# A change to a kernel

A Trainium2 kernel in raw Bass. Each change is traced through the code before it is run; then its result is given, and at the end why.

## The inputs

From the reference program:

~~~python
D_MODEL = 1024
BATCH = 1
SEQ = 1024
DEPTH = 1
DEC_BATCH = 8
DEC_SEQ = 1
PAST_LEN = 8192
PAGE_SIZE = 128
MIX_W = D_MODEL // 2
CHUNK = 128
A_GROUPS = 4
CONV_B = 3
POOL_WINDOWS = (2, 4, 8, 16)
POOL_CTX = 15
CONV_D = 31
N_BRANCH = 4
N_GROUPS_MOE = 4
EXPERTS_PER_GROUP = 8
N_EXPERTS = N_GROUPS_MOE * EXPERTS_PER_GROUP
TOP_K = 2
D_EXPERT = D_MODEL // 4
MOE_BLOCK = 128
EPS = 1e-6
D_IN = 2 * MIX_W + 3 * MIX_W + MIX_W + 2 * MIX_W + N_BRANCH * D_MODEL
SPLITS = (MIX_W, 2 * MIX_W, 3 * MIX_W, 4 * MIX_W, 5 * MIX_W, 6 * MIX_W, 7 * MIX_W, 8 * MIX_W)
kernel_name = 'hybrid_gmlp_conv_pool_conformer_hmoe_step'
~~~

The reference program's inputs, by name, type and shape:

~~~text
x_prompt: float32 [1, 1024, 1024]
x_sample: float32 [8, 1, 1024]
state_conv_b: float32 [1, 8, 2, 512]
state_pool: float32 [1, 8, 15, 512]
state_conv_d: float32 [1, 8, 30, 512]
c_prompt: float32 [1, 1024]
c_sample: float32 [8, 1024]
w_mod: float32 [1, 1024, 6144]
b_mod: float32 [1, 6144]
norm1_g: float32 [1, 1024]
norm2_g: float32 [1, 1024]
w_in: float32 [1, 1024, 8192]
a_ln_g: float32 [1, 512]
a_ln_b: float32 [1, 512]
a_ws: float32 [1, 4, 128, 128]
a_bs: float32 [1, 4, 128]
conv_b_w: float32 [1, 3, 512]
pool_w: float32 [1, 4, 128, 128]
pool_scale: float32 [1, 512]
conv_d_w: float32 [1, 31, 512]
conv_d_b: float32 [1, 512]
d_ln_g: float32 [1, 512]
d_ln_b: float32 [1, 512]
w_branch: float32 [1, 4, 512, 1024]
w_out: float32 [1, 1024, 1024]
w_rg: float32 [1, 1024, 4]
b_rg: float32 [1, 4]
w_re: float32 [1, 1024, 32]
b_re: float32 [1, 32]
w_eg: float32 [1, 32, 1024, 256]
w_eu: float32 [1, 32, 1024, 256]
w_ed: float32 [1, 32, 256, 1024]
final_g: float32 [1024]
~~~

## The kernel

This version passes the check below. Parts that the changes do not touch are left out, as marked.

~~~python
from contextlib import ExitStack
import numpy as np
import concourse.bass as bass
from concourse import mybir
F32 = mybir.dt.float32
F32R = mybir.dt.float32r
I32 = mybir.dt.int32
U32 = mybir.dt.uint32
ALU = mybir.AluOpType
ACT = mybir.ActivationFunctionType
AXX = mybir.AxisListType.X
P = 128
D = 1024
KD = D // P
LP = 1024
NS = 8
T = LP + NS
# ... lines 18 to 20 left out
KW = W // P
NV = 1 + NS
CD = 31
PC = 15
EPS = 1e-6
SLAB = 2 * D
TILES = LP // P + 1
NE = 32
NG = 4
FE = 256
BLOCKS = 50
MIN_BLOCKS = 18
NPAIR = 24
GUW = KD * 2 * FE
YB = 6
EW = GUW + 2 * D
GLW = CD - 1 + T
SW = T + 32
MIX_PAIRS = {"D": 4, "A": 2, "B": 6, "C": 2}
N_GROUPS = 2 * (sum(MIX_PAIRS.values()) + 4 * KD)
# ... lines 41 to 44 left out
def columns():
    at, where = 0, {}
# ... lines 47 to 51 left out
        where[name] = (at, at + n)
        at += n
    return where, at
COLS, SMALL = columns()
LOADED = COLS["modT"][0]
def early_columns():
    at, where = 0, {}
    for name, n in (("wv", KD * W), ("st_d", KW * NS * (CD - 1)), ("st_p", KW * NS * PC), ("alg", W),
                    ("alb", W), ("aws", KW * P), ("abs", KW * P), ("vs", W)):
        where[name] = (at, at + n)
# ... lines 62 to 67 left out
R3W = 535 + KD * 36
class Steps:
    def __init__(self, eng, sem):
        self.eng, self.sem, self.n = eng, sem, 0
    def link(self, ins):
        ins.then_inc(self.sem, 1)
        self.n = self.n + 1
        self.eng.wait_ge(self.sem, self.n)
# ... lines 76 to 78 left out
    def done(self, turns):
        self.n = self.base + turns * self.per
def evacuated(q):
    n = (6 if q % 2 == 0 else 4) + q // 2
    if q >= Q0["C"]:
        n += 1 + min(2, (q - Q0["C"]) // 2)
    return n
def build(nc, A, O):
    ctx = ExitStack()
# ... lines 88 to 145 stand in the diff
            return sm[:, a:b]
# ... lines 147 to 152 stand in the diff
        modT = c("modT").rearrange("p (n v) -> p n v", n=16)
        mod_rows = [S[:, at:at + 512] for at in (SW, SW + 512, 2 * SW + 512)]
        xT = G[:, 0:KD * T].rearrange("p (k t) -> p k t", k=KD)
        gl = G[:, 0:KW * GLW].rearrange("p (c t) -> p c t", c=KW)
        dc = G[:, KW * GLW:].rearrange("p (c t) -> p c t", c=KW)
        vn = G[:, KW * GLW:KW * GLW + 8 * W].rearrange("p (n c) -> p n c", n=8)
        mm = m[:, :].rearrange("p (k t) -> p k t", k=KD)
        yh = y_hi[:, :].rearrange("p (c t) -> p c t", c=KW)
        yl = y_lo[:, :].rearrange("p (c t) -> p c t", c=KW)
        yh3 = y_hi[:, :].rearrange("p (c a t) -> p c a t", c=KW, a=NT)
# ... lines 163 to 184 left out
        def sbf(n, off=0, width=T):
            return S[:, n * SW + off:n * SW + off + width]
# ... lines 187 to 194 left out
        zeros_ready, y_zero = sem("zeros_ready"), sem("y_zero")
# ... lines 196 to 222 left out
        hi_done = sem("hi_done")
        lo_done = sem("lo_done")
        grp = sem("grp")
        evac = [sem("evac0"), sem("evac1")]
# ... lines 227 to 239 left out
        ln_lo = sem("ln_lo")
        dve_step = sem("dve_step")
        stored = sem("stored")
        tails_b = sem("tails_b")
# ... lines 244 to 251 stand in the diff
        o_prod = sem("o_prod")
        o_read = sem("o_read")
        x1_done = sem("x1_done")
        x1_out = [sem("x1_out0"), sem("x1_out1")]
# ... lines 256 to 283 left out
        y1_in = [sem("y1_in%d" % j) for j in range(YB)]
        y2_in = [sem("y2_in%d" % j) for j in range(YB)]
        x1_in = [sem("x1_in%d" % j) for j in range(YB)]
# ... lines 287 to 290 left out
        out_st = [sem("out_st%d" % j) for j in range(YB)]
# ... lines 292 to 297 left out
        def tile_rows(t):
            return (t * P, P) if t < TILES - 1 else (LP, NS)
        def r(name):
            a, b = R3[name] if name in R3 else None
            return r3[:, a:b]
        def send(sp, t):
            at, n = tile_rows(t)
            sp.wait_ge(c_done, t + 1)
            sp.dma_start(O["y"][at:at + n, :], x1[0:n, t % YB, :]).then_inc(out_st[t % YB], 16)
        def load_x1(sp, t):
            at, n = tile_rows(t)
            sp.dma_start(x1[0:n, t % YB, :], x1d[at:at + n, :]).then_inc(x1_in[t % YB], 16)
        def load_rows(sp, dst, dst_s, vec, done):
# ... lines 311 to 318 stand in the diff
        @block.sync
        def _(sp):
            sp.dma_start(sm[:, 0:LOADED], A["small"]).then_inc(small_in, 16)
            def load_slab(j):
                sp.dma_start(slab[j], A["w_mod"][j]).then_inc(slab_in[j if j < 8 else j % 4], 16)
            sp.dma_start(xT, A["xT"]).then_inc(x_in, 16)
            for j in range(8):
                load_slab(j)
                if j == 6:
                    sp.dma_start(mod_const[:, :, :], A["mod_const"].rearrange("p (s n) -> p s n", s=4)).then_inc(const_in, 16)
            rawf = raw[:, :, :].rearrange("p a n -> p (a n)")
            sp.dma_start(m[:, 0:KD * W], A["early"][:, 0:KD * W]).then_inc(wv_in, 16)
            sp.dma_start(m[:, KD * W:EARLY_LOADED], A["early"][:, KD * W:]).then_inc(early_in, 16)
            sp.dma_start(rawf, A["w_mix"][0]).then_inc(raw_in, 16)
# ... lines 333 to 341 left out
            sp.dma_start(O["keep_b"], A["state_b"][:, 1:2, :]).then_inc(stored, 16)
            sp.dma_start(O["keep_p"], A["state_p"][:, 1:PC, :]).then_inc(stored, 16)
            sp.dma_start(O["keep_d"], A["state_d"][:, 1:CD - 1, :]).then_inc(stored, 16)
            pair, gpair = 0, 0
            for name in ("D", "A", "gA", "B", "gB", "C", "gC", "gD"):
                n = MIX_PAIRS.get(name, KD)
                src, at = (A["w_mix"], pair) if name in MIX_PAIRS else (A["w_gate"], gpair)
                q0 = Q0[name]
                width = src.shape[2]
                with sp.Fori(1 if name == "D" else 0, n) as i:
                    sp.wait_ge(hi_done, q0 + 2 * i)
                    sp.wait_ge(lo_done, q0 + 2 * i)
                    sp.dma_start(rawf[:, 0:width], src[bass.ds(at + i, 1)].rearrange("o p n -> (o p) n")
                                 ).then_inc(raw_in, 16)
                    if name not in MIX_PAIRS:
                        for a in range(2):
                            sp.dma_start(yd[bass.ds((i + (MIN_BLOCKS + gpair)) * P, P), a * 512:(a + 1) * 512],
                                         zeros[:, :]).then_inc(y_zero, 16)
# ... lines 360 to 363 left out
                if name == "D":
# ... lines 365 to 368 left out
                    sp.dma_start(O["v_s"], e("vs")[0:NS, :]).then_inc(stored, 16)
                if name == "gA":
                    sp.wait_ge(evac[0], evacuated(8))
                    sp.dma_start(O["tail_d"], gl[:, :, LP:LP + CD - 1 + NS]).then_inc(stored, 16)
            sp.wait_ge(tails_b, 1)
# ... lines 374 to 405 stand in the diff
                at, n = tile_rows(t)
                sp.wait_ge(x1_done, t + 1)
                sp.dma_start(x1d[at:at + n, :], xt[0:n, t % 2, :]).then_inc(x1_out[t % 2], 16)
                sp.wait_ge(h2_done, t + 1)
                sp.dma_start(h2d[at:at + n, :], h2[0:n, t % 2, :]).then_inc(h2_out[t % 2], 16)
                if t + 2 < TILES:
                    sp.wait_ge(x1_out[t % 2], 16 * (t // 2 + 1))
                    n2 = tile_rows(t + 2)[1]
                    sp.dma_start(xt[0:n2, t % 2, :], A["x_tok"][(t + 2) * P:(t + 2) * P + n2, :]
                                 ).then_inc(xt_in[t % 2], 16)
# ... lines 416 to 421 left out
            rest = sp.value_load(block_e[0:1, BLOCKS:BLOCKS + 1], min_val=0, max_val=NPAIR - 1)
            def load_experts(i, s, wait):
                ex = sp.value_load(block_e[0:1, bass.ds(2 * i + s, 1)], min_val=0, max_val=NE - 1)
                if wait:
                    sp.wait_ge(gu_prod, 2 * i + s - 1)
                sp.dma_start(we[:, s, 0:GUW], A["w_exp"][bass.ds(ex, 1), :, 0:GUW].rearrange("o p n -> (o p) n")
                             ).then_inc(we_in[s], 16)
                if wait:
                    sp.wait_ge(y_prod, 2 * i + s - 1)
                sp.dma_start(we[:, s, GUW:], A["w_exp"][bass.ds(ex, 1), :, GUW:].rearrange("o p n -> (o p) n")
# ... lines 432 to 442 stand in the diff
            for t in range(TILES):
                send(sp, t)
                if t >= 1 and t + YB - 1 < TILES:
                    sp.wait_ge(out_st[t - 1], 16)
                    load_x1(sp, t + YB - 1)
            for j in range(YB):
                sp.wait_ge(out_st[j], 16 * (2 if j + YB < TILES else 1))
            sp.wait_ge(stored, 16 * 7)
        @block.tensor
        def _(pe):
# ... lines 453 to 471 left out
            for t in range(TILES):
                at, n = tile_rows(t)
# ... lines 474 to 488 left out
            def group(q, s, before, rh, rl, nk):
                pe.wait_ge(hi_done, q + 1)
                pe.wait_ge(lo_done, q + 1)
# ... lines 492 to 512 left out
            for g in range(KW):
# ... lines 514 to 519 left out
                pe.wait_ge(evac[s], evacuated(q))
# ... lines 521 to 533 left out
            def ln_sums(which):
                pe.wait_ge(evac[which], evacuated(Q0["C"] + which) - 1)
# ... lines 536 to 544 left out
            for ch in range(KW):
# ... lines 546 to 552 left out
                group(q, ch % 2, evacuated(q), h3h, h3l, KD)
            pool_mix(2)
            group(Q0["gC"], 0, evacuated(Q0["gC"]), h3h, h3l, KD)
            pool_mix(3)
            pe.wait_ge(y_done, 3 * KW)
# ... lines 558 to 568 stand in the diff
                if t < 2:
                    pe.wait_ge(evac[t], evacuated(N_GROUPS - 2 + t) + 1)
# ... lines 571 to 577 stand in the diff
                mmi.then_inc(o_prod, 1)
            def turn_h2(t):
                at, n = tile_rows(t)
                pe.wait_ge(h2_done, t + 1)
                if t:
                    pe.wait_ge(h2T_done, t)
                for k in range(KD):
                    mmi = pe.transpose(ps[:, 4 + k // 4, (k % 4) * P:(k % 4) * P + n],
                                       h2[0:n, t % 2, k * P:(k + 1) * P], ident[0:n, 0:n])
                mmi.then_inc(h2_turned, 1)
            def logits(t):
                at, n = tile_rows(t)
# ... lines 590 to 595 stand in the diff
                mmi.then_inc(logit_prod, 1)
            for t in range(TILES + 2):
                if t < TILES:
                    project(t)
# ... lines 600 to 613 left out
            def turn(i, s, first=False):
# ... lines 615 to 662 left out
        def _(act):
            act.wait_ge(x_in, 16)
            act.wait_ge(small_in, 16)
            for k in range(KD):
                if k >= 2:
                    act.wait_ge(sq_added, max(1, k - 2))
                act.activation(sbf(k % 2), xT[:, k, :], ACT.Square).then_inc(sq_ready, 1)
            act.wait_ge(rstd_in, 1)
            act.activation(sbf(0), sbf(0), ACT.Sqrt).then_inc(rstd_ready, 1)
            act.wait_ge(h_f32, 1)
            act.activation(h_hi[:, :, LP:T], h_f[:, :, LP:T], ACT.Copy).then_inc(h_hi_done, 1)
            for k in range(KD):
                act.activation(h_hi[:, k, 0:LP], xT[:, k, 0:LP], ACT.Identity, bias=modT[:, k, 0:1],
                               scale=modT[:, 8 + k, 0:1]).then_inc(h_hi_done, 1)
                if k in (2, 5):
                    half = slice((k // 3) * KD * W // 2, (k // 3 + 1) * KD * W // 2)
                    act.wait_ge(wv_in, 16)
                    act.activation(y_hi[:, half], e("wv")[:, half], ACT.Copy).then_inc(wv_hi, 1)
            def split_hi(pr, s, wait=True):
                act.wait_ge(raw_in, 16 * (pr + 1))
                if wait:
                    act.wait_ge(grp, 2 * pr + s - 1)
                act.activation(w_hi[:, s, :, :].rearrange("p k n -> p (k n)"), raw[:, s, :], ACT.Copy
                               ).then_inc(hi_done, 1)
# ... lines 687 to 702 left out
            with act.Fori(0, 4) as i:
                split_hi(i + 1, 0)
                act.wait_ge(grp, 2 * i + 2)
                act.wait_ge(evac[0], evacuated(0) + i)
                act.activation(three(sbf(0)), pset(1), ACT.Sigmoid).then_inc(evac[1], 1)
                split_hi(i + 1, 1)
            for g in range(KW):
                q, s = Q0["A"] + g, g % 2
                act.wait_ge(grp, q + 1)
                if g < 2:
                    act.wait_ge(evac[0], evacuated(6) + 1)
                else:
                    act.wait_ge(y_done, g - 1)
                act.activation(smp[:, s, :], ps[:, 3 * s, 400:400 + NS], ACT.Identity, bias=c("bs00")[:, g:g + 1],
# ... lines 717 to 722 stand in the diff
                    act.wait_ge(grp, q0 + 2 * i + 1)
                    act.wait_ge(evac[1], evacuated(q0 + 1) + i)
                    act.activation(three(sbf(0)), pset(0), ACT.Sigmoid).then_inc(evac[0], 1)
                    if more:
                        split_hi(q0 // 2 + i + 1, 0)
# ... lines 728 to 737 stand in the diff
                act.wait_ge(grp, q + 1)
                if j % 3 == 0:
                    act.wait_ge(evac[(q - 2) % 2] if j else evac[1], evacuated(q - 2) + 1 if j else evacuated(q - 1) + 1)
                    act.activation(three(sbf(0)), pset(s), ACT.Copy).then_inc(evac[s], 1)
# ... lines 742 to 746 left out
            for ch in range(KW):
# ... lines 748 to 751 left out
                act.wait_ge(grp, q + 1)
# ... lines 753 to 756 left out
                act.activation(three(sbf(0, PC)), pset(s), ACT.Copy).then_inc(evac[s], 1)
# ... lines 758 to 762 left out
            gates("gC")
            act.wait_ge(ln_y, KW)
            act.wait_ge(grp, Q0["gD"])
# ... lines 766 to 786 stand in the diff
            def h2_columns(t):
                n = tile_rows(t)[1]
                act.wait_ge(h2_turned, t + 1)
                if t:
                    act.wait_ge(logit_prod, t)
                act.activation(h2T[:, :, 0:n].rearrange("p (a k) n -> p a k n", a=2),
                               ps[:, 4:6, :].rearrange("p a (k n) -> p a k n", k=4)[:, :, :, 0:n], ACT.Copy
                               ).then_inc(h2T_done, 1)
            def exponentials(t):
                n = tile_rows(t)[1]
                act.wait_ge(gexp_in, t + 1)
                act.activation(rt[0:n, 60:64], rt[0:n, 0:4], ACT.Exp, bias=rt[0:n, 142:143],
                               accum_out=rt[0:n, 143:144]).then_inc(gexp_done, 1)
                act.wait_ge(eexp_in, t + 1)
                act.activation(rt[0:n, 145:146], rt[0:n, 144:145], ACT.Exp).then_inc(eexp_done, 1)
# ... lines 802 to 809 left out
            act.wait_ge(y_zero, 16 * 2 * (BLOCKS - MIN_BLOCKS))
# ... lines 811 to 817 left out
            def silu(b, s, used=True):
# ... lines 819 to 821 left out
                act.activation(sg[:, :], ps[:, 2 + s, 0:FE], ACT.Silu).then_inc(silu_done, 1)
            def store(b, s):
                act.wait_ge(y_copied, b + 1)
                act.dma_start(yd[bass.ds(b * P, P), :], yb[:, s, :]).then_inc(y_out[s], 16)
# ... lines 826 to 840 left out
            def scale_y1(t):
                n, j = tile_rows(t)[1], t % YB
                act.wait_ge(y1_in[j], 16 * (t // YB + 1))
# ... lines 844 to 846 left out
            for t in range(TILES + 1):
# ... lines 848 to 854 left out
                if t:
                    n, v = tile_rows(t - 1)[1], 2 * ((t - 1) % 2) + 1
                    act.wait_ge(c_var, t)
                    act.activation(cs[0:n, v:v + 1], cs[0:n, v:v + 1], ACT.Sqrt).then_inc(c_rstd, 1)
        @block.gpsimd
        def _(pool):
            pool.memset(zeros[:, :], 0.0).then_inc(zeros_ready, 1)
# ... lines 862 to 869 left out
            def split_lo(pr, s, wait=True):
                pool.wait_ge(raw_in, 16 * (pr + 1))
                pool.wait_ge(hi_done, 2 * pr + s + 1)
                if wait:
                    pool.wait_ge(grp, 2 * pr + s - 1)
                pool.tensor_tensor(w_lo[:, s, :, :].rearrange("p k n -> p (k n)"), raw[:, s, :],
                                   w_hi[:, s, :, :].rearrange("p k n -> p (k n)").bitcast(F32), ALU.subtract
                                   ).then_inc(lo_done, 1)
            pool.wait_ge(mod_ready, 3)
            split_lo(0, 0, False)
            split_lo(0, 1, False)
# ... lines 881 to 897 stand in the diff
            pool.wait_ge(h2_out[0], 16 * 5)
            pool.wait_ge(h2_out[1], 16 * 4)
            for ch in range(2):
                for t in range(TILES):
                    n = tile_rows(t)[1]
                    j = ch * TILES + t
                    pool.indirect_dma_start(
                        tabd, bass.IndirectOffsetOnAxis(ap=slots[0:n, j:j + 1].bitcast(U32), axis=0),
                        tokid[0:n, t:t + 1], None).then_inc(ids_done, 16)
            pool.wait_ge(ids_done, 16 * 2 * TILES)
            rest = pool.value_load(block_e[0:1, BLOCKS:BLOCKS + 1], min_val=0, max_val=NPAIR - 1)
            def gather(i, s, used=True):
# ... lines 910 to 912 left out
                pool.dma_start(idx[:, s:s + 1], tabd[bass.ds(b * P, P), :]).then_inc(idx_in[s], 16)
# ... lines 914 to 928 left out
            for t in range(TILES):
                n, s = tile_rows(t)[1], t % YB
                if t >= YB:
                    pool.wait_ge(c_done, t - YB + 1)
# ... lines 933 to 939 left out
        def _(dve):
            steps = Steps(dve, dve_step)
            link = steps.link
            SUB, ADD, MUL = ALU.subtract, ALU.add, ALU.mult
            tt, ts, stt, cp = dve.tensor_tensor, dve.tensor_scalar, dve.scalar_tensor_tensor, dve.tensor_copy
            for k in range(1, KD):
# ... lines 946 to 948 left out
                tt(sbf(2), sbf(0 if k == 1 else 2), sbf(k % 2), ADD).then_inc(sq_added, 1)
# ... lines 950 to 954 left out
            for k in range(KD):
                tt(xT[:, k, :], xT[:, k, :], sbf(0), MUL).then_inc(scaled, 1)
            def modulation(s, scale):
                R, at = mod_rows[s], slice(scale, scale + 64)
# ... lines 959 to 961 left out
                dve.engine_nop().then_inc(mod_ready, 1)
# ... lines 963 to 972 left out
            tt(hs, hs, modT[:, 0:8, 1:NV], ADD).then_inc(h_f32, 1)
            for k in range(KD):
# ... lines 975 to 978 left out
                tt(h_lo[:, k, :], hk, h_hi[:, k, :].bitcast(F32), SUB).then_inc(h_lo_done, 1)
# ... lines 980 to 998 left out
            for ch in range(KW):
                scr = sbf(2, 0, NS * (CD - 1)).rearrange("p (b l) -> p b l", b=NS)
                link(tt(scr, st_d[:, ch], cdw[:, ch, 0:CD - 1].unsqueeze(1).to_broadcast([P, NS, CD - 1]), MUL))
                link(dve.tensor_reduce(dsums[:, ch, :], scr, AXX, ADD))
                link(dve.tensor_reduce(psums[:, ch, :], st_p[:, ch, :, PC + 1 - 2 ** (ch + 1):PC], AXX, ADD))
            link(dve.memset(gl[:, :, 0:CD - 1], 0.0))
            with dve.Fori(0, 4) as i:
                dve.wait_ge(evac[1], evacuated(1) + 1 + i)
# ... lines 1007 to 1013 stand in the diff
                q, s = Q0["A"] + g, g % 2
                dve.wait_ge(gate_prod, g + 1)
                if g:
                    dve.wait_ge(y_done, g)
                tt(sbf(2, 0, LP).rearrange("p (a n t) -> p a n t", a=2, n=4), ps[:, 6:8, :].rearrange("p a (n t) -> p a n t", n=4),
                   abs_[:, g, :].unsqueeze(1).unsqueeze(1).to_broadcast([P, 2, 4, P]), ADD).then_inc(gate_read, 1)
                dve.wait_ge(gate_read, g + 1)
                dve.wait_ge(evac[s], evacuated(q) + 1)
                link(tt(sbf(2, 0, LP), sbf(2, 0, LP), sbf(s, 0, LP), MUL))
# ... lines 1023 to 1029 left out
            def first_tap(ch):
                link(ts(dc[:, ch, 0:LP], gl[:, ch, 0:LP], cdw[:, ch, 0:1], c("cdb")[:, ch:ch + 1], MUL, ADD))
                link(stt(dc[:, ch, LP:T], gl[:, ch, GLW - NS:GLW], cdw[:, ch, CD - 1:CD], dsums[:, ch, :], MUL, ADD))
                link(ts(dc[:, ch, LP:T], dc[:, ch, LP:T], c("cdb")[:, ch:ch + 1], None, ADD))
            def merge(name, i, j):
                q0 = Q0[name]
                dve.wait_ge(grp, q0 + 2 * i + 2)
                dve.wait_ge(evac[0], evacuated(q0) + i + 1)
                mj = mm[:, bass.ds(j, 1), :].rearrange("p o t -> p (o t)")
                if name == "gA":
                    tt(three(mj), pset(1), three(sbf(0)), MUL).then_inc(evac[1], 1)
# ... lines 1041 to 1050 stand in the diff
                    merge(name, i, i)
                    for k in range(4):
                        for ch in chunks:
                            tap(ch, 1 + 4 * i + k)
                steps.done(KD - 1)
                merge(name, KD - 1, KD - 1)
# ... lines 1057 to 1061 left out
            for ch in range(KW):
                q = Q0["B"] + 3 * ch
                cx, o = sbf(1, 0, T + 2), sbf(2)
                dve.wait_ge(grp, q + 2)
                dve.wait_ge(evac[q % 2], evacuated(q) + 1)
                s = (q + 1) % 2
                tt(three(cx[:, 2:]), pset(s), three(sbf(0)), MUL).then_inc(evac[s], 1)
                dve.wait_ge(evac[s], evacuated(q + 1) + 1)
# ... lines 1070 to 1078 left out
                dve.wait_ge(grp, q + 3)
                tt(three(o), pset(s), three(o), MUL).then_inc(evac[s], 1)
                dve.wait_ge(evac[s], evacuated(q + 2) + 1)
                split_y(ch, o)
            dve.wait_ge(y_done, 2 * KW)
            dve.engine_nop().then_inc(tails_b, 1)
            gates("gB", (2, 3))
            dve.wait_ge(stored, 16 * 5)
            dve.engine_nop().then_inc(ln_in, 1)
            dve.wait_ge(ln_prod, KW)
            ts(three(ln_row(0)), pset(0), 1.0 / W, None, MUL).then_inc(evac[0], 1)
            dve.wait_ge(evac[0], evacuated(Q0["C"]))
            for ch in range(KW):
                tt(dc[:, ch, :], dc[:, ch, :], ln_row(0), SUB).then_inc(ln_mean, 1)
            dve.wait_ge(ln_prod, 2 * KW)
            ts(three(ln_row(1)), pset(1), 1.0 / W, EPS, MUL, ADD).then_inc(evac[1], 1)
            dve.wait_ge(evac[1], evacuated(Q0["C"] + 1))
            dve.reciprocal(ln_row(1), ln_row(1)).then_inc(ln_rstd, 1)
            dve.memset(sbf(0, 0, PC), 0.0).then_inc(gap_zero, 1)
            X = PC + LP
            for ch in range(KW):
                q, s = Q0["C"] + ch, ch % 2
                x0 = sbf(0, 0, PC + T)
                dve.wait_ge(evac[s], evacuated(q) + 1)
                if ch:
                    dve.wait_ge(y_done, 2 * KW + ch)
                src, width = x0, 1
                for d in range(ch + 1):
                    dst = sbf(1 + d % 2, 0, PC + T)
                    lo = 2 * width - 1
                    link(tt(dst[:, lo:X], src[:, lo:X], src[:, lo - width:X - width], ADD))
                    src, width = dst, 2 * width
# ... lines 1111 to 1116 left out
                stt(p[:, X:X + NS], p[:, X:X + NS], 1.0 / width, x0[:, X:X + NS], MUL, SUB).then_inc(pooled, 1)
# ... lines 1118 to 1120 left out
                dve.wait_ge(evac[s], evacuated(q) + 2)
                split_y(ch, o)
            dve.wait_ge(y_done, 3 * KW)
            dve.engine_nop().then_inc(tails_p, 1)
            dve.wait_ge(ln_mean, KW)
            dve.wait_ge(ln_rstd, 2)
            for ch in range(KW):
                tt(dc[:, ch, :], dc[:, ch, :], ln_row(1), MUL).then_inc(ln_norm, 1)
            gates("gC")
            for ch in range(KW):
# ... lines 1131 to 1142 stand in the diff
            link(dve.memset(slots[:, :], 0))
            link(dve.memset(rt[:, 40:48], -3.0e38))
            two = lambda ap: ap.rearrange("p (a n) -> p a n", a=2)
# ... lines 1146 to 1151 stand in the diff
                    dve.wait_ge(h2_out[s], 16 * (t // 2))
                    dve.wait_ge(h2_turned, t - 1)
                tt(two(h2[0:n, s, :]), ps[0:n, 2 * s:2 * s + 2, :], two(R[0:n, 0, :]), MUL).then_inc(o_read, 1)
                dve.wait_ge(o_read, t + 1)
                dve.wait_ge(xt_in[s], 16 * (t // 2 + 1))
                tt(xt[0:n, s, :], h2[0:n, s, :], xt[0:n, s, :], ADD).then_inc(x1_done, 1)
                dve.wait_ge(x1_sq, t + 1)
                dve.wait_ge(x1_done, t + 1)
                link(ts(z[:, 141:142], z[:, 140:141], 1.0 / D, EPS, MUL, ADD))
# ... lines 1161 to 1163 left out
                tt(h2[0:n, s, :], h2[0:n, s, :], R[0:n, 2, :], ADD).then_inc(h2_done, 1)
            def route(t):
# ... lines 1166 to 1182 left out
                tt(z[:, 144:145], z[:, 105:106], z[:, 104:105], SUB).then_inc(eexp_in, 1)
# ... lines 1184 to 1283 left out
def kernel(**inputs):
# ... lines 1285 to 1308 left out
    mod_const = np.zeros((4, 32, 4, 512), f)
# ... lines 1310 to 1325 left out
    for ch in range(KW):
        order += [ga + ch * P, gg + ch * P]
    order += [u + ch * P for ch in range(KW)]
    for ch in range(KW):
# ... lines 1330 to 1347 left out
    arrays = dict(
        small=small, xT=chan(x, KD), early=early,
        w_mod=kmaj(a["w_mod"][0]).reshape(P, KD, 3, SLAB).transpose(2, 1, 0, 3).reshape(24, P, SLAB),
        mod_const=mod_const.reshape(P, -1), w_mix=w_mix, w_gate=w_gate,
        w_out=kmaj(a["w_out"][0]), x_tok=x, routing=routing,
        tokid=(np.arange(P)[:, None] + P * np.arange(TILES)[None, :]).astype(np.int32),
# ... lines 1354 to 1359 left out
    A = {k: nc.dram_tensor(k, v.shape, mybir.dt.from_np(v.dtype), kind="ExternalInput").ap() for k, v in arrays.items()}
# ... lines 1361 to 1371 left out
~~~

## The check

Each version is built for the chip and then run in the instruction-level simulator with its race detector on. The run must end, and the outputs must be finite and agree with the reference within bounds. A version can fail by a data race, a semaphore race, a deadlock, NaN or inf, wrong values, a read of memory that it has not written, or a refusal by the build. The simulator fills memory that was never written with NaN and refuses most reads of bytes that still belong to an earlier tile.

## Change 1, to the kernel above

~~~diff
--- before.py
+++ after.py
@@ -88,58 +88,49 @@
     with ctx:
         def sem(name):
             return ctx.enter_context(nc.semaphore(name))
-        sm = ctx.enter_context(nc.sbuf_tensor("sm", [P, SMALL], F32))
-        with ExitStack() as c0:
-            h_area = c0.enter_context(nc.sbuf_tensor("h_area", [P, 2, KD * T], F32))
-            c0.enter_context(nc.sbuf_tensor("below_w_lo", [P, 2 * KW * T + 4 * KD * P], F32))
-            mod_const = c0.enter_context(nc.sbuf_tensor("mod_rows_const", [P, 4, 512], F32))
-        with ExitStack() as ch:
-            h_hi = ch.enter_context(nc.sbuf_tensor("h_hi", [P, KD, T], F32R))
-            h_lo = ch.enter_context(nc.sbuf_tensor("h_lo", [P, KD, T], F32R))
-            with ExitStack() as c1:
-                y_hi = c1.enter_context(nc.sbuf_tensor("y_hi", [P, KW * T], F32R))
-                y_lo = c1.enter_context(nc.sbuf_tensor("y_lo", [P, KW * T], F32R))
-                raw = c1.enter_context(nc.sbuf_tensor("raw", [P, 2, KD * P], F32))
-                w_hi = c1.enter_context(nc.sbuf_tensor("w_hi", [P, 2, KD, P], F32R))
-                w_lo = c1.enter_context(nc.sbuf_tensor("w_lo", [P, 2, KD, P], F32R))
-                G = c1.enter_context(nc.sbuf_tensor("G", [P, KW * GLW + KW * T], F32))
-                S = c1.enter_context(nc.sbuf_tensor("S", [P, 3 * SW], F32))
-                zeros = c1.enter_context(nc.sbuf_tensor("zeros", [P, 512], F32))
-                m = c1.enter_context(nc.sbuf_tensor("m", [P, KD * T], F32))
-            with ExitStack() as c2:
-                wo_hi = c2.enter_context(nc.sbuf_tensor("wo_hi", [P, KD, D], F32R))
-                wo_lo = c2.enter_context(nc.sbuf_tensor("wo_lo", [P, KD, D], F32R))
-                wo_raw = c2.enter_context(nc.sbuf_tensor("wo_raw", [P, 2, D], F32))
-                xt = c2.enter_context(nc.sbuf_tensor("xt", [P, 2, D], F32))
-                h2 = c2.enter_context(nc.sbuf_tensor("h2", [P, 2, D], F32))
-                h2T = c2.enter_context(nc.sbuf_tensor("h2T", [P, KD, P], F32))
-                sq = c2.enter_context(nc.sbuf_tensor("sq", [P, D], F32))
-                rows = c2.enter_context(nc.sbuf_tensor("rows", [P, 3, D], F32))
-                rows_s = c2.enter_context(nc.sbuf_tensor("rows_s", [P, 3, D], F32))
-                r3 = c2.enter_context(nc.sbuf_tensor("r3", [P, R3W], F32))
-                MK = c2.enter_context(nc.sbuf_tensor("MK", [P, 3, TILES * NE], F32))
-                rt = c2.enter_context(nc.sbuf_tensor("rt", [P, 160], F32))
-                ri = c2.enter_context(nc.sbuf_tensor("ri", [P, 16], U32))
-                wts = c2.enter_context(nc.sbuf_tensor("wts", [P, 2, TILES], F32))
-                slots = c2.enter_context(nc.sbuf_tensor("slots", [P, 2 * TILES], I32))
-                tokid = c2.enter_context(nc.sbuf_tensor("tok_ids", [P, TILES], I32))
-                zero_ids = c2.enter_context(nc.sbuf_tensor("zero_ids", [P, BLOCKS], I32))
-                table = c2.enter_context(nc.sbuf_tensor("table", [P, BLOCKS], I32))
-                block_e = c2.enter_context(nc.sbuf_tensor("block_e", [P, BLOCKS + 2], I32))
-                cmp_ = c2.enter_context(nc.sbuf_tensor("cmp", [P, BLOCKS * NE], F32))
+        def tensor(name, shape, dtype=F32, where=ctx):
+            return where.enter_context(nc.sbuf_tensor(name, shape, dtype))
+        sm = tensor("sm", [P, SMALL])
+        wts = tensor("wts", [P, 2, TILES])
+        slots = tensor("slots", [P, 2 * TILES], I32)
+        block_e = tensor("block_e", [P, BLOCKS + 2], I32)
         with ExitStack() as c3:
-            we = c3.enter_context(nc.sbuf_tensor("we", [P, 2, EW], F32))
-            xg = c3.enter_context(nc.sbuf_tensor("xg", [P, 2, D], F32))
-            xgT = c3.enter_context(nc.sbuf_tensor("xgT", [P, 2, KD, P], F32))
-            idx = c3.enter_context(nc.sbuf_tensor("idx", [P, 2], I32))
-            sg = c3.enter_context(nc.sbuf_tensor("sg", [P, FE], F32))
-            hm = c3.enter_context(nc.sbuf_tensor("hm", [P, FE], F32))
-            hmT = c3.enter_context(nc.sbuf_tensor("hmT", [P, 2, P], F32))
-            yb = c3.enter_context(nc.sbuf_tensor("yb", [P, 2, D], F32))
-            g2r = c3.enter_context(nc.sbuf_tensor("g2r", [P, 2, D], F32))
-            fg = c3.enter_context(nc.sbuf_tensor("fg", [P, D], F32))
-            x1 = c3.enter_context(nc.sbuf_tensor("x1", [P, YB, D], F32))
-            cs = c3.enter_context(nc.sbuf_tensor("cs", [P, 8], F32))
+            we = tensor("we", [P, 2, EW], F32, c3)
+            xg = tensor("xg", [P, 2, D], F32, c3)
+            xgT = tensor("xgT", [P, 2, KD, P], F32, c3)
+            idx = tensor("idx", [P, 2], I32, c3)
+            sg = tensor("sg", [P, FE], F32, c3)
+            hm = tensor("hm", [P, FE], F32, c3)
+            hmT = tensor("hmT", [P, 2, P], F32, c3)
+            yb = tensor("yb", [P, 2, D], F32, c3)
+            g2r = tensor("g2r", [P, 2, D], F32, c3)
+            fg = tensor("fg", [P, D], F32, c3)
+            x1 = tensor("x1", [P, YB, D], F32, c3)
+            cs = tensor("cs", [P, 8], F32, c3)
+        def area(name, width, *holders):
+            out = []
+            for tensors in holders:
+                with ExitStack() as held:
+                    out += [tensor(*t, held) for t in tensors]
+            tensor(name, [P, width])
+            return out
+        h_area, h_hi, h_lo, wo_hi, wo_lo = area(
+            "area_h", 2 * KD * T, [("h_f32_area", [P, 2, KD * T], F32)],
+            [("h_hi", [P, KD, T], F32R), ("h_lo", [P, KD, T], F32R)],
+            [("wo_hi", [P, KD, D], F32R), ("wo_lo", [P, KD, D], F32R)])
+        y_hi, y_lo, xt, h2, turn, MK, rt, ri, r3, tokid, zero_ids = area(
+            "area_y", 2 * KW * T, [("y_hi", [P, KW * T], F32R), ("y_lo", [P, KW * T], F32R)],
+            [("xt", [P, 2, D], F32), ("h2", [P, 2, D], F32), ("turn", [P, 2 * D], F32),
+             ("MK", [P, 3, TILES * NE], F32), ("rt", [P, 160], F32), ("ri", [P, 16], U32), ("r3", [P, R3W], F32),
+             ("tok_ids", [P, TILES], I32), ("zero_ids", [P, BLOCKS], I32)])
+        raw = tensor("raw", [P, 2, KD * P])
+        _, mod_const, w_hi, w_lo, rows = area(
+            "area_w", 4 * KD * P, [("below_mod_const", [P, 2 * KD * P], F32), ("mod_rows_const", [P, 4, 512], F32)],
+            [("w_hi", [P, 2, KD, P], F32R), ("w_lo", [P, 2, KD, P], F32R)], [("rows", [P, 3, D], F32)])
+        G, m_hi = area("area_G", KW * GLW + KW * T, [("G", [P, KW * GLW + KW * T], F32)], [("m_hi", [P, KD, T], F32R)])
+        S = tensor("S", [P, 3 * SW])
+        zeros = tensor("zeros", [P, 512])
+        m, m_lo = area("area_m", KD * T, [("m", [P, KD * T], F32)], [("m_lo", [P, KD, T], F32R)])
         ps = ctx.enter_context(nc.psum_tensor("ps", [P, 8, 512], F32))
         def c(name):
             a, b = COLS[name]
@@ -147,6 +138,11 @@
         def e(name):
             a, b = ECOLS[name]
             return m[:, a:b]
+        h2T = turn[:, 0:D].rearrange("p (k n) -> p k n", k=KD)
+        sq = turn[:, D:2 * D]
+        cmp_ = turn[:, 0:BLOCKS * NE]
+        rows_s = S[:, 0:3 * D].rearrange("p (j n) -> p j n", j=3)
+        wo_raw = [raw[:, 0, :], raw[:, 1, :], S[:, 2 * SW:2 * SW + D]]
         h_f = h_area[:, 1, :].rearrange("p (k t) -> p k t", k=KD)
         ident, ones = c("ident"), c("ones")
         cT = c("cT").rearrange("p (k v) -> p k v", k=KD)
@@ -244,8 +240,10 @@
         tails_p = sem("tails_p")
         m_ready = sem("m_ready")
         m_hi_done, m_lo_done = sem("m_hi_done"), sem("m_lo_done")
-        wo_in = [sem("wo_in0"), sem("wo_in1")]
-        wo_hi_done, wo_lo_done = sem("wo_hi_done"), sem("wo_lo_done")
+        wo_in = [sem("wo_in%d" % j) for j in range(3)]
+        wo_hi_done = sem("wo_hi_done")
+        wo_lo_done = [sem("wo_lo_even"), sem("wo_lo_odd")]
+        rows_s_in = sem("rows_s_in")
         r3_in = sem("r3_in")
         rows_in = sem("rows_in")
         xt_in = [sem("xt_in0"), sem("xt_in1")]
@@ -311,8 +309,10 @@
             by_vector = modd.rearrange("s (j v) n -> s v j n", v=32)
             halves = slice(2 * (vec % 2), 2 * (vec % 2) + 2)
             two_ = lambda ap: ap.rearrange("p (a n) -> p a n", a=2)
-            sp.dma_start(two_(dst), by_vector[vec // 2, 0, halves, :].partition_broadcast(P)).then_inc(done, 16)
-            sp.dma_start(two_(dst_s), by_vector[vec // 2, 1:NV, halves, :]).then_inc(done, 16)
+            if dst is not None:
+                sp.dma_start(two_(dst), by_vector[vec // 2, 0, halves, :].partition_broadcast(P)).then_inc(done, 16)
+            if dst_s is not None:
+                sp.dma_start(two_(dst_s), by_vector[vec // 2, 1:NV, halves, :]).then_inc(done, 16)
         def pooled_in(ch):
             return 2 if ch % 2 == 0 else 1
         block = ctx.enter_context(nc.Block())
@@ -374,32 +374,34 @@
             sp.dma_start(O["tail_b"], tail_b).then_inc(stored, 16)
             sp.wait_ge(tails_p, 1)
             sp.dma_start(O["tail_p"], tail_p).then_inc(stored, 16)
-            sp.wait_ge(evac[1], evacuated(N_GROUPS - 1) + 1)
+            def load_wo(k):
+                if k >= 3:
+                    for a in range(2):
+                        sp.wait_ge(wo_lo_done[a], (k - 1 - a) // 2)
+                sp.dma_start(wo_raw[k % 3], A["w_out"][:, k, :]).then_inc(wo_in[k % 3], 16)
+            def load_x(t):
+                at, n = tile_rows(t)
+                sp.dma_start(xt[0:n, t % 2, :], A["x_tok"][at:at + n, :]).then_inc(xt_in[t % 2], 16)
+            sp.wait_ge(hi_done, N_GROUPS)
+            sp.wait_ge(lo_done, N_GROUPS)
+            for k in range(3):
+                load_wo(k)
             sp.wait_ge(grp, N_GROUPS)
-            sp.wait_ge(stored, 16 * 7)
-            def load_wo(i, s):
-                sp.dma_start(wo_raw[:, s, :], A["w_out"][:, bass.ds(2 * i + s, 1), :].rearrange("p o n -> p (o n)")
-                             ).then_inc(wo_in[s], 16)
-            def load_x(t, s):
-                at, n = t * P, P
-                sp.dma_start(xt[:, s, :], A["x_tok"][bass.ds(at, n), :]).then_inc(xt_in[s], 16)
-            for s in range(2):
-                load_wo(0, s)
-            with sp.Fori(1, KD // 2) as i:
-                for s in range(2):
-                    sp.wait_ge(wo_hi_done, 2 * i + s - 1)
-                    sp.wait_ge(wo_lo_done, 2 * i + s - 1)
-                    load_wo(i, s)
-            load_x(0, 0)
-            load_x(1, 1)
-            sp.wait_ge(m_lo_done, KD)
-            sp.wait_ge(m_hi_done, KD)
-            sp.wait_ge(y_zero, 16 * 2 * (BLOCKS - MIN_BLOCKS))
             sp.wait_ge(mod_stored, 32)
-            for j, vec in enumerate((0, 2, 1)):
-                load_rows(sp, rows[:, j, :], rows_s[0:NS, j, :], vec, rows_in)
+            vectors = (0, 2, 1)
+            load_x(0)
+            for k in range(3, KD):
+                if k < 6:
+                    load_rows(sp, rows[:, k - 3, :], None, vectors[k - 3], rows_in)
+                load_wo(k)
+            load_x(1)
             sp.dma_start(r3[:, :], A["routing"]).then_inc(r3_in, 16)
             sp.dma_start(tokid[:, :], A["tokid"]).then_inc(r3_in, 16)
+            sp.wait_ge(wo_lo_done[0], KD // 2)
+            sp.wait_ge(wo_lo_done[1], KD // 2)
+            sp.wait_ge(m_lo_done, KD)
+            for j, vec in enumerate(vectors):
+                load_rows(sp, None, rows_s[0:NS, j, :], vec, rows_s_in)
             sp.wait_ge(table_zero, 1)
             sp.dma_start(tabd.rearrange("(p b) o -> p (b o)", p=P), zero_ids[:, :]).then_inc(table_out, 16)
             for t in range(TILES):
@@ -432,11 +434,13 @@
                              ).then_inc(wd_in[s], 16)
             for s in range(2):
                 load_experts(0, s, False)
+            for s in range(2):
+                load_experts(1, s, True)
             load_rows(sp, g2r[:, 0, :], g2r[0:NS, 1, :], 3, g2_in)
             sp.dma_start(fg[:, :], A["final_g"]).then_inc(fg_in, 16)
             for t in range(YB):
                 load_x1(sp, t)
-            with sp.Fori(1, NPAIR) as i:
+            with sp.Fori(2, NPAIR) as i:
                 with sp.If(i < rest + 1):
                     for s in range(2):
                         load_experts(i, s, True)
@@ -558,11 +562,6 @@
             group(Q0["gC"] + 1, 1, evacuated(Q0["gC"] + 1), yh3, yl3, KW)
             pairs_of("gC", 1)
             pairs_of("gD")
-            pe.wait_ge(r3_in, 32)
-            pe.wait_ge(wo_hi_done, KD)
-            pe.wait_ge(wo_lo_done, KD)
-            pe.wait_ge(m_hi_done, KD)
-            pe.wait_ge(m_lo_done, KD)
             def project(t):
                 at, n = tile_rows(t)
                 b = 2 * (t % 2)
@@ -571,7 +570,10 @@
                 else:
                     pe.wait_ge(o_read, t - 1)
                 for k in range(KD):
-                    for x, (l, w) in enumerate(((h_hi, wo_hi), (h_hi, wo_lo), (h_lo, wo_hi))):
+                    if t == 0:
+                        pe.wait_ge(wo_lo_done[k % 2], k // 2 + 1)
+                        pe.wait_ge(m_lo_done, k + 1)
+                    for x, (l, w) in enumerate(((m_hi, wo_hi), (m_hi, wo_lo), (m_lo, wo_hi))):
                         for a in range(2):
                             mmi = pe.matmul(ps[0:n, b + a, :], l[:, k, at:at + n], w[:, k, a * 512:(a + 1) * 512],
                                             start=(k == 0 and x == 0), stop=(k == KD - 1 and x == 2))
@@ -590,6 +592,8 @@
                 pe.wait_ge(h2T_done, t + 1)
                 if t:
                     pe.wait_ge(logit_read, t)
+                else:
+                    pe.wait_ge(r3_in, 32)
                 for k in range(KD):
                     mmi = pe.matmul(ps[0:n, 6, 0:36], h2T[:, k, 0:n], r("wr").rearrange("p (k n) -> p k n", k=KD)[:, k, :],
                                     start=(k == 0), stop=(k == KD - 1))
@@ -717,6 +721,10 @@
                                scale=c("ws00")[:, g:g + 1])
                 act.activation(three(sbf(s)), pset(s), ACT.Gelu_apprx_tanh).then_inc(evac[s], 1)
                 split_hi(q // 2 + 1, s)
+            def merged_hi(j):
+                act.wait_ge(m_ready, j + 1)
+                act.activation(m_hi[:, bass.ds(j, 1), :].rearrange("p o t -> p (o t)"),
+                               mm[:, bass.ds(j, 1), :].rearrange("p o t -> p (o t)"), ACT.Copy).then_inc(m_hi_done, 1)
             def gates(name):
                 q0 = Q0[name]
                 def pair(i, more=True):
@@ -728,10 +736,16 @@
                         act.wait_ge(grp, q0 + 2 * i + 2)
                         split_hi(q0 // 2 + i + 1, 1)
                 act.wait_ge(y_done, KW * (1 + "ABCD".index(name[1])))
-                with act.Fori(0, KD if name != "gD" else KD - 1) as i:
+                if name != "gD":
+                    with act.Fori(0, KD) as i:
+                        pair(i)
+                    return
+                pair(0)
+                with act.Fori(1, KD - 1) as i:
                     pair(i)
-                if name == "gD":
-                    pair(KD - 1, False)
+                    merged_hi(i - 1)
+                pair(KD - 1, False)
+                merged_hi(KD - 2)
             gates("gA")
             for j in range(3 * KW):
                 q, s = Q0["B"] + j, j % 2
@@ -766,21 +780,15 @@
             for ch in range(KW):
                 act.activation(yh[:, ch, :], dc[:, ch, :], ACT.Copy).then_inc(ln_y, 1)
             gates("gD")
-            act.wait_ge(m_ready, 1)
+            act.wait_ge(grp, N_GROUPS - 1)
             for k in range(KD):
-                act.activation(h_hi[:, k, :], mm[:, k, :], ACT.Copy).then_inc(m_hi_done, 1)
-            def split_wo(i, s):
-                act.wait_ge(wo_in[s], 16 * (i + 1))
-                act.activation(wo_hi[:, bass.ds(2 * i + s, 1), :].rearrange("p o n -> p (o n)"), wo_raw[:, s, :], ACT.Copy
-                               ).then_inc(wo_hi_done, 1)
-            with act.Fori(0, KD // 2) as i:
-                for s in range(2):
-                    split_wo(i, s)
+                if k == 2:
+                    merged_hi(KD - 1)
+                act.wait_ge(wo_in[k % 3], 16 * (k // 3 + 1))
+                act.activation(wo_hi[:, k, :], wo_raw[k % 3], ACT.Copy).then_inc(wo_hi_done, 1)
             def normalise(t):
                 n, s = tile_rows(t)[1], t % 2
                 act.wait_ge(x1_done, t + 1)
-                if t == 0:
-                    act.wait_ge(r3_in, 32)
                 act.activation(sq[0:n, :], xt[0:n, s, :], ACT.Square, accum_out=rt[0:n, 140:141]).then_inc(x1_sq, 1)
                 act.wait_ge(x1_var, t + 1)
                 act.activation(rt[0:n, 141:142], rt[0:n, 141:142], ACT.Sqrt).then_inc(x1_rstd, 1)
@@ -881,17 +889,10 @@
             with pool.Fori(1, N_GROUPS // 2) as i:
                 for s in range(2):
                     split_lo(i, s)
-            def split_wo_lo(i, s):
-                pool.wait_ge(wo_in[s], 16 * (i + 1))
-                pool.wait_ge(wo_hi_done, 2 * i + s + 1)
-                pool.tensor_tensor(wo_lo[:, bass.ds(2 * i + s, 1), :].rearrange("p o n -> p (o n)"), wo_raw[:, s, :],
-                                   wo_hi[:, bass.ds(2 * i + s, 1), :].rearrange("p o n -> p (o n)").bitcast(F32),
-                                   ALU.subtract).then_inc(wo_lo_done, 1)
-            with pool.Fori(0, KD // 2) as i:
-                for s in range(2):
-                    split_wo_lo(i, s)
-            pool.wait_ge(m_hi_done, KD)
-            pool.wait_ge(m_lo_done, KD)
+            for k in range(0, KD, 2):
+                pool.wait_ge(wo_hi_done, k + 1)
+                pool.tensor_tensor(wo_lo[:, k, :], wo_raw[k % 3], wo_hi[:, k, :].bitcast(F32), ALU.subtract
+                                   ).then_inc(wo_lo_done[0], 1)
             pool.memset(zero_ids[:, :], 0).then_inc(table_zero, 1)
             pool.wait_ge(slots_done, 1)
             pool.wait_ge(table_out, 16)
@@ -1007,7 +1008,7 @@
                 tt(three(gl[:, bass.ds(i, 1), CD - 1:].rearrange("p o t -> p (o t)")), pset(0), three(sbf(0)), MUL
                    ).then_inc(evac[0], 1)
             dve.wait_ge(evac[0], evacuated(8))
-            def split_y(ch, src, only_lo=False):
+            def split_y(ch, src):
                 link(cp(yh[:, ch, :], src))
                 tt(yl[:, ch, :], src, yh[:, ch, :].bitcast(F32), SUB).then_inc(y_done, 1)
             for g in range(KW):
@@ -1041,10 +1042,25 @@
                 else:
                     tt(three(sbf(1)), pset(1), three(sbf(0)), MUL).then_inc(evac[1], 1)
                     dve.wait_ge(evac[1], evacuated(q0 + 1) + i + 1)
-                    link(tt(mj, mj, sbf(1), ADD))
+                    if name == "gD":
+                        tt(mj, mj, sbf(1), ADD).then_inc(m_ready, 1)
+                        dve.wait_ge(m_ready, j + 1)
+                    else:
+                        link(tt(mj, mj, sbf(1), ADD))
+            def merged_lo(j):
+                dve.wait_ge(m_hi_done, j + 1)
+                one = lambda ap: ap[:, bass.ds(j, 1), :].rearrange("p o t -> p (o t)")
+                tt(one(m_lo), one(mm), one(m_hi).bitcast(F32), SUB).then_inc(m_lo_done, 1)
             def gates(name, chunks=()):
                 for ch in chunks:
                     first_tap(ch)
+                if name == "gD":
+                    merge(name, 0, 0)
+                    with dve.Fori(1, KD) as i:
+                        merge(name, i, i)
+                        merged_lo(i - 1)
+                    merged_lo(KD - 1)
+                    return
                 adds = 0 if name == "gA" else 1
                 with dve.Fori(0, KD - 1) as i:
                     steps.loop(i, 0, adds + 4 * len(chunks))
@@ -1131,12 +1147,10 @@
                 dve.wait_ge(ln_y, KW + ch + 1)
                 tt(yl[:, ch, :], dc[:, ch, :], yh[:, ch, :].bitcast(F32), SUB).then_inc(y_done, 1)
             gates("gD")
-            dve.engine_nop().then_inc(m_ready, 1)
-            for k in range(KD):
-                dve.wait_ge(m_hi_done, k + 1)
-                tt(h_lo[:, k, :], mm[:, k, :], h_hi[:, k, :].bitcast(F32), SUB).then_inc(m_lo_done, 1)
-            dve.wait_ge(m_lo_done, KD)
-            dve.wait_ge(rows_in, 16 * 6)
+            for k in range(1, KD, 2):
+                dve.wait_ge(wo_hi_done, k + 1)
+                tt(wo_lo[:, k, :], wo_raw[k % 3], wo_hi[:, k, :].bitcast(F32), SUB).then_inc(wo_lo_done[1], 1)
+            dve.wait_ge(rows_in, 16 * 3)
             dve.wait_ge(r3_in, 32)
             M1, M2, MS = (MK[:, j, :].rearrange("p (t e) -> p t e", t=TILES) for j in range(3))
             link(dve.memset(MK[:, :, (TILES - 1) * NE:], 0.0))
@@ -1146,6 +1160,8 @@
             def residual(t):
                 n, s = tile_rows(t)[1], t % 2
                 R = rows if t < TILES - 1 else rows_s
+                if t == TILES - 1:
+                    dve.wait_ge(rows_s_in, 16 * 3)
                 z = rt[0:n, :]
                 dve.wait_ge(o_prod, t + 1)
                 if t >= 2:
~~~

### Trace

1. The diff, in order:
 - Allocation is rebuilt around `area`. `wts`, `slots` and `block_e` become permanent, the c3 tensors start after them, `wo_hi/wo_lo` lie over h, the tile tensors over y, `rows` over w, `m_hi` over `G`, `m_lo` over `m`.
 - `h2T`, `sq`, `cmp_`, `rows_s` and `wo_raw` become views.
 - Semaphores: `wo_in` x3, `wo_lo_done` x2, `rows_s_in`.
 - `load_rows` takes None.
 - SP loads wo, x and rows with new waits, and expert pair 1 before g2r, fg and x1.
 - PE waits per k in `project(0)`, and `r3_in` moves to `logits`.
 - ACT adds `merged_hi` and splits wo by k. Pool takes even k, DVE odd k.
 - DVE adds `merged_lo` and the `rows_s_in` wait.

2. Sizes in fp32. area_h 2*8*1032 = 16512, against wo 16384. area_y 8256, against 2048*3 + 864 + 160 + 16 + 823 + 9 + 50 = 8066. area_w 4096: `mod_const` keeps the offset of `w_lo`, 2048; rows take 3072. G is 4*1062 + 4*1032 = 8376, against `m_hi` 8256. S is 3*1064 = 3192, against `rows_s` 3072 and `wo_raw[2]` ending at 2128 + 1024 = 3152. All fit. The old c1 stack had the same sum, so growth is 88 columns, 352 bytes. SMALL is not printed, so no total forms.

3. Does `m_hi` overwrite live G? ACT enters gD after `act.wait_ge(y_done, KW * (1 + "ABCD".index(name[1])))`, 16 for D. The last `y_done` come from the `tt` reading `dc`, and each waited for `ln_y`. The `gl` store of `tail_d` is among the five that `dve.wait_ge(stored, 16 * 5)` covers, earlier on DVE. Nothing printed reads G later.

4. Does `m_lo` destroy `m`? `m_lo[j]` and `mm[j]` are the same bytes, each element read and written at one address by one `tt`. ACT's read of `mm[j]` ends before `m_hi_done` j+1, for which `merged_lo` waits. Each merge in gD increments `m_ready` and waits j+1 on DVE, so the value is also complete for DVE. Exact in-place operation closes it.

5. Do ACT and DVE block each other in gD? ACT: pair(0); for i = 1..6, pair(i), `merged_hi(i-1)`; pair(7); `merged_hi(6)`. DVE: merge(0); for i = 1..7, merge(i), `merged_lo(i-1)`. At i = 1, merge(1) needs the sigmoid of pair(1), which needs only evacuation by merge(0); `merged_hi(0)` needs `m_ready` 1, and then `merged_lo(0)` gets `m_hi_done` 1. At i = 7, merge(7) needs pair(7), and `merged_lo(6)` needs 7, given after pair(7). `merged_lo(7)` needs 8, which ACT gives before its k = 2. ACT's k = 0 and 1 need only the first wo loads. SP issues those after `hi_done` and `lo_done` reach N_GROUPS, made by pair(6)'s splits. No cycle appears.

6. The wo ring. Load k waits `wo_lo_done[a] >= (k-1-a)//2`. k=3 replaces 0: even >= 1. k=4 replaces 1: odd >= 1. k=5 replaces 2: even >= 2. k=6 replaces 3: odd >= 2. k=7 replaces 4: even >= 3. Each is exactly the count after the replaced chunk. Its low part follows `wo_hi_done`, so both reads are over. Each `wo_in` has one DMA in flight, which meets the Trainium skill's rule in its DMA page of one semaphore per in-flight slot.

7. Is h still read when `wo_hi[0]` is written? ACT waits `grp >= N_GROUPS - 1`, leaving one group open. The printed gC pair uses `h3h, h3l` first and `yh3, yl3` second, so the open group reads y. Low writes follow `wo_hi_done`. The initial loads touch only `raw`, already split, and sbf(2), which gD's merge does not use.

8. area_y against the last group: `load_x(0)` is after `sp.wait_ge(grp, N_GROUPS)`, with r3 and tokid behind it. DVE's MK and rt memsets follow merge(7), which waits the same count. Pool's `zero_ids` follows `wo_hi_done` 7, after `merged_hi(7)`, hence after merge(7). Closed for all three engines.

9. `rows` overwrite w after `grp` N_GROUPS; `rows_in` 48 counts exactly three DMAs. `rows_s` overwrites S only after `wo_lo_done` 4 and 4, and `m_lo_done` 8, so sbf(0), sbf(1) and `wo_raw[2]` are finished. DVE waits 48 on `rows_s_in` at t = 8.

10. `project(0)` at k waits for the parity count k//2+1 and `m_lo_done` k+1; at k = 7 these are 4 and 8. They imply the high halves, and later tiles follow on PE. `normalise(0)` loses `r3_in` but reads no r3; `logits(0)` now waits 32, and DVE keeps its wait. The function `turn` in the PE block is local and leaves the tensor views intact. `cmp_` covers `h2T` and part of `sq`; its writing lines are not printed, and the block table needs finished routing, after `logit_prod`.

11. The c3 overlay now falls on different tensors. From area_h's start, by sizes alone: we 0-12288, xg to 14336, xgT to 16384, sg to 16642, hm 16898, hmT 17154, yb 19202, g2r 21250, fg 22274, x1 28418. So sg, hm, hmT and yb fall on xt and h2; g2r and fg on h2 and turn; x1 on turn, MK, rt, ri, r3, tokid, zero_ids, raw and rows. Could an outgoing x1 store still read xt when sg is written? `load_x1` reads x1d, and the printed `x1_out` waits in the tile loop cover only tiles 0 to 6, so the `x1_out` completion for tiles 7 and 8 likely sits in the omitted lines just before `rest`, ahead of the expert loads. Pool waits for all of `h2_out`. The deciding line for xt is not printed; what the passing code needs for x1d supports it.

12. tokid and DVE state under x1: SP first runs `load_experts(1, s, True)`, waiting `gu_prod` 1 and 2 and `y_prod` 1 and 2. Block output needs DVE work after its routing, and gathers follow `ids_done` over 18 scatters, so tokid is read. The loop then starts at 2 and repeats no load. At least 2064/128, so 17 blocks, exist, so pair 1 always runs. `y_prod` 2 needs no g2r, fg or x1 in the printed lines.

13. Removed waits: `y_zero` guarded zeros, now outside every overlay and still awaited by ACT. `stored` 112 moves to the end; the sources of tail_b and tail_p are defined in omitted lines and nothing printed places them in a reused area.

14. No fault follows from the printed code. The riskiest access is x1 over tokid and the routing scratch, closed by `load_experts(1, s, True)` with its `gu_prod` and `y_prod` waits. The remaining risk is in the omitted `x1_out` wait, the tail sources and the unprinted small table. The forecast is a pass.

Verdict before the run: it passes the check (chance of passing: 82 in 100).

### Result

The version passed the check.

## Why change 1 passed

A near version failed with a data race:

~~~text
RaceCondition: Single-core race (core 0)
WRITE(S) without proper synchronization with prior op READ(S) which is DVE instruction #440, but this WRITE is only synchronized with DVE instructions through #439. The current op is SDMA packets on HWDGE queue of SP (qSPDynamicHW) engines 0,1,2,3,4,5,6,7 (#165 on engine 0).
Prior Instruction I-5451 : DVE TensorTensor wait:S[wo_hi_done]>=6 out=[dt.float32r@wo_lo_set+5120:[[8192, 128], [1, 1024]]] in=[dt.float32@S_set+2128:[[3192, 128], [1, 1024]], dt.float32@wo_hi_set+5120:[[8192, 128], [1, 1024]]] op=AluOpType.subtract  update:S[wo_lo_odd]++1
[cut]
~~~

From that version to this one:

~~~diff
--- before.py
+++ after.py
@@ -399,4 +399,5 @@
             sp.dma_start(tokid[:, :], A["tokid"]).then_inc(r3_in, 16)
             sp.wait_ge(wo_lo_done[0], KD // 2)
+            sp.wait_ge(wo_lo_done[1], KD // 2)
             sp.wait_ge(m_lo_done, KD)
             for j, vec in enumerate(vectors):
~~~

The change makes `rows_s` a view of columns 0 to 3072 of `S`, while `wo_raw[2]` is columns 2128 to 3152 of the same tensor. Rows 0 and 1 of `rows_s` end at 2048. Row 2 covers 2048 to 3072, so its DMA overwrites chunk bytes.

`wo_raw[2]` holds chunks 2 and 5. DVE reads chunk 5 in its odd loop, waiting `wo_hi_done` 6. SP's last ring wait on the odd semaphore, at k = 7, is (7-1-1)//2 = 2, which covers k = 1 and 3 only. `m_lo_done` KD does not help: `merged_lo(KD - 1)` precedes the odd loop on DVE. The line that closes it is `sp.wait_ge(wo_lo_done[1], KD // 2)`, count 4, while the chunk 5 subtract makes 3.

The near version lacks that line. Its message names the reader: `in=[dt.float32@S_set+2128`, `wait:S[wo_hi_done]>=6`, output at 5120 = 5*1024, `update:S[wo_lo_odd]++1`. SP's DMA was ordered with DVE through #439 but not #440. The writer is likely the third `rows_s` load; the message gives its queue and eight engines, which fits the eight rows of `rows_s[0:NS]`, but not its tensor. The deciding rule, that a write must be ordered after earlier reads of its bytes, comes from the message. The pass settles nothing about the chip.

The trace in hindsight. Step 9 decided it: it requires both counts of 4 before `S` is overwritten and names `wo_raw[2]`.

Step 5, "which needs only evacuation by merge(0)": the sigmoid also waits `grp` at q0+3. Step 5, "made by pair(6)'s splits": that gives `hi_done`; `lo_done` comes from Pool's `split_lo`. Step 13, "`stored` 112 moves to the end": the final `stored` wait already stood there; an earlier copy was removed. None changes the outcome.

Steps 11, 12 and 13 rested partly on left-out lines: the `x1_out` wait, the expert-block ordering and the tail sources. The run reports no fault there, on the simulator only.

To carry over. When a staging ring's last slot shares bytes with a later load, and two engines consume the ring, check that the load waits for the final count of each engine, since the ring's own refill waits stop short of the last chunks.
